# A change to a kernel

A Trainium2 kernel in Tile for eight cores. Each change is traced through the code before it is run; then its result is given, and at the end why.

## The inputs

From the reference program:

~~~python
D_MODEL = 1024
BATCH = 1
SEQ = 256
DEPTH = 2
HEAD_DIM = 64
A_HEADS = D_MODEL // HEAD_DIM
A_CONFIGS = ((128, 1), (512, 4), (2048, 16))
N_A_GROUPS = len(A_CONFIGS)
B_Q_HEADS = D_MODEL // HEAD_DIM
B_KV_HEADS = 2
B_GROUP = B_Q_HEADS // B_KV_HEADS
B_WINDOW = 128
BLOCK = 128
D_FF = 2816
N_EXPERTS = 8
TOP_K = 2
D_EXPERT = 3584
PLE_DIM = 256
ROPE_THETA = 10000.0
EPS = 1e-6
NEG_INF = -1e30
N_A_LAYERS = (DEPTH + 1) // 2
N_B_LAYERS = DEPTH // 2
N_DENSE = (DEPTH + 1) // 2
N_MOE = DEPTH // 2
kernel_name = "yoco_dilated_swa_sink_moe_ple"
_drawn_inputs = setup_float32
def setup_float32(seed: int = 0) -> dict:
    key = jax.random.key(0)
    ks = iter(jax.random.split(key, 32))
    f32 = jnp.float32
    def w(shape, fan_in):
        return jax.random.normal(next(ks), shape, f32) * (fan_in ** -0.5)
    def gain(shape):
        return 1.0 + 0.05 * jax.random.normal(next(ks), shape, f32)
    qkv_cols = N_A_GROUPS * 3 * A_HEADS * HEAD_DIM
    return {
        "x": jax.random.normal(next(ks), (BATCH, SEQ, D_MODEL), f32),
        "p": jax.random.normal(next(ks), (DEPTH, BATCH, SEQ, PLE_DIM), f32),
        "attn_norm": gain((DEPTH, D_MODEL)),
        "ffn_norm": gain((DEPTH, D_MODEL)),
        "a_w_qkv": w((N_A_LAYERS, D_MODEL, qkv_cols), D_MODEL),
        "a_w_o": w((N_A_LAYERS, A_HEADS * HEAD_DIM, D_MODEL), A_HEADS * HEAD_DIM),
        "kv_norm": gain((D_MODEL,)),
        "kv_w": w((D_MODEL, 2 * B_KV_HEADS * HEAD_DIM), D_MODEL),
        "b_w_q": w((N_B_LAYERS, D_MODEL, B_Q_HEADS * HEAD_DIM), D_MODEL),
        "b_sinks": jax.random.normal(next(ks), (N_B_LAYERS, B_Q_HEADS), f32),
        "b_w_o": w((N_B_LAYERS, B_Q_HEADS * HEAD_DIM, D_MODEL), B_Q_HEADS * HEAD_DIM),
        "dense_w1": w((N_DENSE, D_MODEL, D_FF), D_MODEL),
        "dense_w3": w((N_DENSE, D_MODEL, D_FF), D_MODEL),
        "dense_w2": w((N_DENSE, D_FF, D_MODEL), D_FF),
        "moe_router": w((N_MOE, D_MODEL, N_EXPERTS), D_MODEL),
        "moe_w1": w((N_MOE, N_EXPERTS, D_MODEL, D_EXPERT), D_MODEL),
        "moe_w3": w((N_MOE, N_EXPERTS, D_MODEL, D_EXPERT), D_MODEL),
        "moe_w2": w((N_MOE, N_EXPERTS, D_EXPERT, D_MODEL), D_EXPERT),
        "ple_norm": gain((DEPTH, D_MODEL)),
        "ple_w_gate": w((DEPTH, D_MODEL, D_MODEL), D_MODEL),
        "ple_w_proj": w((DEPTH, PLE_DIM, D_MODEL), PLE_DIM),
        "final_norm": gain((D_MODEL,)),
    }
def setup_float32(seed=0):
    import zlib
    import numpy as np
    out = dict(_drawn_inputs(seed))
    spreads = {}
    factors = {'kv_norm': 2.892, 'b_sinks': 2.8, 'ple_norm': 2.959}
    for name, (base, spread) in spreads.items():
        noise = np.random.default_rng([zlib.crc32(name.encode()), seed]).standard_normal(out[name].shape)
        drawn = base * np.exp(spread * noise) if base else spread * noise
        out[name] = __import__('jax').numpy.asarray(drawn.astype(out[name].dtype))
    for name, factor in factors.items():
        out[name] = (out[name] * factor).astype(out[name].dtype)
    return out
def setup_inputs():
    return {k: jnp.asarray(v).astype(jnp.bfloat16) for k, v in setup_float32(0).items()}
~~~

## The kernel

This version passes the check below. Parts that the changes do not touch are left out, as marked.

~~~python
import contextlib
import ml_dtypes
import numpy as np
import concourse.bass as bass
from concourse import mybir
ALU = mybir.AluOpType
AF = mybir.ActivationFunctionType
AX = mybir.AxisListType
BF = mybir.dt.bfloat16
F16 = mybir.dt.float16
F32 = mybir.dt.float32
U32 = mybir.dt.uint32
GROUPS = [list(range(8))]
ALL = ("core_a", "core_b", "hbm")
DILS = (1, 4, 16)
CAP = 96
def input_shard_spec():
    return {
        "p": (None, None, ALL, None),
        "a_w_o": (None, ALL, None),
        "b_w_q": (None, None, ALL),
        "b_sinks": (None, ALL),
# ... lines 23 to 30 left out
def _constants(nc):
    q = np.arange(128)[:, None]
    k = np.arange(128)[None, :]
    neg = -1e30
    diag = [np.where((k <= q) & ((q - k) % d == 0), 0.0, neg) for d in DILS]
    prev = [np.where(((q + 128 - k) % d == 0) & ((q + 128 - k) // d <= 128), 0.0, neg) for d in DILS]
    swa = [np.where(k <= q, 0.0, neg), np.where(q + 128 - k <= 127, 0.0, neg), np.where(k <= q, 0.0, neg)]
    cb = np.concatenate([np.eye(128), *diag, *prev, *swa], axis=1).astype(ml_dtypes.bfloat16)
    perm = np.zeros((128, 128))
    for m in range(128):
        perm[(m // 64) * 64 + (m % 64 + 32) % 64, m] = 1.0
    tri = (np.arange(128)[:, None] < np.arange(128)[None, :]).astype(np.float64)
    inv = 1.0 / (10000.0 ** (np.arange(32, dtype=np.float32) / 32))
    ang = np.arange(256, dtype=np.float32)[None, :] * inv[:, None].astype(np.float32)
    cos = np.tile(np.cos(ang), (4, 1))
    sin = np.tile(np.concatenate([-np.sin(ang), np.sin(ang)], axis=0), (2, 1))
    sl = np.arange(CAP)
    iota = np.concatenate([sl, sl[:32], sl[32:64], sl[32:64], sl[64:], sl[64:]])
    iota = np.tile(iota[None, :], (128, 1))
    c16 = np.concatenate([np.eye(128), perm, tri, np.ones((128, 128)), cos, sin, iota], axis=1).astype(np.float16)
    blk = (np.arange(128)[:, None] % 32 == np.arange(128)[None, :] % 32).astype(np.float32)
    c32 = np.concatenate([blk, np.full((128, 32), -0.5, np.float32)], axis=1).astype(np.float32)
    return nc.inline_tensor(cb, name="kcb"), nc.inline_tensor(c16, name="kc16"), nc.inline_tensor(c32, name="kc32")
def kernel(tc, ins, outs):
    nc = tc.nc
    with contextlib.ExitStack() as es:
        es.enter_context(tc.manual_schedule())
        _body(tc, nc, ins, outs[0], es)
def _body(tc, nc, ins, out, es):
    V, S_, G, T, SY = nc.vector, nc.scalar, nc.gpsimd, nc.tensor, nc.sync
    W = es.enter_context(tc.sbuf_pool(name="big", bufs=1))
    P = es.enter_context(tc.sbuf_pool(name="gen", bufs=1))
    P2 = es.enter_context(tc.psum_pool(name="p2", bufs=2))
    P1 = es.enter_context(tc.psum_pool(name="p1", bufs=2))
    def bank2():
        return P2.tile([128, 2, 512], F32, tag="S1", name="S1")
    turn = [0]
    def bank(dt=F32, tag="R"):
        if tag == "S0":
            tag = "S0" + "ab"[turn[0] % 2]
            turn[0] += 1
        return P1.tile([128, 512 if dt == F32 else 1024], dt, tag=tag, name=tag, bufs=2 if tag == "R" else 1)
    CH, NCH, EBASE = 4096, 42, 14 * 4096
    ZB, ZD = 105984, 149504
    zones = {"a": [EBASE, ZB], "b": [ZB, ZD], "d": [ZD, NCH * CH]}
    def early(shape, dt, name, zone="a"):
        size = (int(np.prod(shape[1:])) * mybir.dt.size(dt) + 31) // 32 * 32
        z = zones[zone]
        t = W.tile(shape, dt, name=name, offset=z[0])
        z[0] += size
        assert z[0] <= z[1], (name, zones)
        return t
    DEPTH = 3
    paced = []
    def ld(out, in_):
        i = SY.dma_start(out=out, in_=in_)
        if len(paced) >= DEPTH:
            tc.add_manual_dep(i.ins, paced[-DEPTH].ins.name,
                              mybir.DependencyInfo(mybir.DependencyClass.Sync, mybir.DependencyReason.DATA), reason="pace")
        paced.append(i)
        return i
    W1, W3, W2 = [], [], []
    src1 = ins["moe_w1"][0, 0].rearrange("(k p) f -> p k f", p=128)
    src3 = ins["moe_w3"][0, 0].rearrange("(k p) f -> p k f", p=128)
    src2 = ins["moe_w2"][0, 0].rearrange("(f p) d -> p f d", p=128)
    nch = [0]
    def load_moe(limit):
        while nch[0] < NCH and (nch[0] + 1) * CH <= limit:
            i = nch[0]
            nch[0] += 1
            if i < 28:
                j = i // 2
                w, src, dst = (W3, src3, "W3") if i % 2 else (W1, src1, "W1")
                t = W.tile([128, 8, 256], BF, name=f"{dst}_{j}", offset=i * CH)
                for k in range(0, 8, 4):
                    ld(t[:, k : k + 4, :], src[:, k : k + 4, 256 * j : 256 * j + 256])
            else:
                j = i - 28
                w = W2
                t = W.tile([128, 2, 1024], BF, name=f"W2_{j}", offset=i * CH)
                for k in range(2):
                    ld(t[:, k, :], src2[:, 2 * j + k, :])
            w.append(t)
    kcb, kc16, kc32 = _constants(nc)
    xf = ins["x"][0]
    xa = early([128, 2, 1024], BF, "xa")
    for t in range(2):
        S_.dma_start(out=xa[:, t, :], in_=xf[128 * t : 128 * t + 128, :])
    cid = P.tile([128, 256], F16, name="cid")
    c16 = P.tile([128, 2 * 128 + 3 * 256], F16, name="c16")
    c32 = P.tile([128, 160], F32, name="c32")
    graw = early([64, 128], BF, "graw")
    zero = P.tile([128, 512], F16, name="zero", tag="rcv0", bufs=1)
    V.memset(zero[:], 0.0)
    SY.dma_start(out=cid[:], in_=kc16[:, 0:256])
    pid = SY.partition_id()
    for nm, r, m in (("attn_norm", 0, 16), ("ffn_norm", 16, 16), ("ple_norm", 32, 16)):
        G.dma_start(out=graw[r : r + m, :], in_=ins[nm][:, :].rearrange("l (k p) -> (l k) p", p=128))
    G.dma_start(out=graw[48:56, :], in_=ins["kv_norm"][:].rearrange("(k p) -> k p", p=128))
    S_.dma_start(out=c32[:], in_=kc32[:, :])
    S_.dma_start(out=c16[:], in_=kc16[:, 256:1280])
    id16, perm = cid[:, 0:128], cid[:, 128:256]
    tri, ones = c16[:, 0:128], c16[:, 128:256]
    cosT, sinT, iota = (c16[:, 256 + 256 * i : 512 + 256 * i] for i in range(3))
    blk, mhalf = c32[:, 0:128], c32[:, 128:160]
    cb = early([128, 128 * 10], BF, "cb", zone="d")
    idb = cb[:, 0:128]
    mdiag, mprev, mswa = (cb[:, 128 + 384 * i : 512 + 384 * i] for i in range(3))
    wq = ins["a_w_qkv"][0].rearrange("(k p) (g c) -> p k g c", p=128, c=1024)
    wqkv = [None] * 9
    for n, (g, t) in enumerate([(g, t) for g in range(3) for t in range(2)] + [(g, 2) for g in range(3)]):
        w = early([128, 8, 128], BF, f"wqkv{g}{t}")
        SY.dma_start(out=w[:], in_=wq[:, :, 3 * g + t, bass.ds(pid * 128, 128)])
        wqkv[3 * g + t] = w
        if n == 1:
            SY.dma_start(out=cb[:], in_=kcb[:, :])
    wo = early([128, 1024], BF, "wo", zone="b")
    SY.dma_start(out=wo[:], in_=ins["a_w_o"][0])
    xr = P.tile([128, 256], BF, name="xr")
    for c in range(4):
        SY.dma_start(out=xr[32 * c : 32 * c + 32, :], in_=xf[bass.ds(pid * 32, 32), 256 * c : 256 * c + 256])
    dw1 = early([128, 8, 352], BF, "dw1", zone="b")
    dw3 = early([128, 8, 352], BF, "dw3", zone="b")
    for k in range(0, 8, 4):
        for w, nm in ((dw1, "dense_w1"), (dw3, "dense_w3")):
            ld(w[:, k : k + 4, :], ins[nm][0].rearrange("(k p) f -> p k f", p=128)[:, k : k + 4, :])
    dw2 = early([128, 3, 1024], BF, "dw2", zone="b")
    ld(dw2[:, 0:2, :], ins["dense_w2"][0][0:256, :].rearrange("(k p) f -> p k f", p=128))
    ld(dw2[0:96, 2, :], ins["dense_w2"][0][256:352, :])
    prs = [early([32, 256], BF, f"pr{l}", zone="b") for l in range(2)]
    wp0 = early([128, 2, 1024], BF, "wp0", zone="b")
    ld(wp0[:], ins["ple_w_proj"][0].rearrange("(k p) f -> p k f", p=128))
    wg0 = early([128, 8, 1024], BF, "wg0", zone="b")
    for k in range(8):
        ld(wg0[:, k, :], ins["ple_w_gate"][0][128 * k : 128 * k + 128, :])
    bwq = early([128, 8, 128], BF, "bwq", zone="d")
    ld(bwq[:], ins["b_w_q"][0].rearrange("(k p) f -> p k f", p=128))
    kvw = early([128, 8, 128], BF, "kvw", zone="d")
    kvsrc = ins["kv_w"].rearrange("(k p) (j f) -> p k j f", p=128, j=2)
    for j in range(2):
        ld(kvw[:, :, 64 * j : 64 * j + 64], kvsrc[:, :, j, bass.ds((pid // 4) * 64, 64)])
    bwo = early([128, 1024], BF, "bwo", zone="d")
    ld(bwo[:], ins["b_w_o"][0])
    rt = P.tile([128, 8, 8], BF, name="rt")
    snk = P.tile([128, 2], BF, name="snk")
    grow = P.tile([128, 2, 256], BF, name="grow")
    load_moe(EBASE)
    wb = P1.tile([128, 512], F32, tag="R", name="R")
    for _ in range(20):
        T.matmul(wb[:], zero[:, 0:128], zero[:], start=True, stop=True)
    nsnk = P.tile([128, 2], F32, name="nsnk")
# ... lines 182 to 185 left out
    st = [P.tile([128, 3], F32, name=f"st{t}") for t in range(2)]
    gT = P.tile([128, 64], F32, name="gT")
    g16 = early([64, 128], F16, "g16")
    S_.activation(junk[:], xa[:, 0, :], AF.Square, accum_out=st[0][:, 0:1])
    V.tensor_tensor_reduce(out=xs[1][:], in0=xa[:, 1, :], in1=xa[:, 1, :], scale=1.0, scalar=0.0,
                           op0=ALU.mult, op1=ALU.add, accum_out=st[1][:, 0:1])
    for t in range(2):
        V.tensor_scalar(st[t][:, 1:2], st[t][:, 0:1], 1.0 / 1024, 1e-6, ALU.mult, ALU.add)
        G.tensor_tensor(st[t][:, 2:3], st[t][:, 1:2], mhalf[:, 0:1], ALU.pow)
    for l in range(2):
        G.dma_start(out=prs[l][:], in_=ins["p"][l, 0])
    G.dma_start(out=rt[:], in_=ins["moe_router"][0].rearrange("(k p) f -> p k f", p=128))
    G.dma_start(out=snk[:], in_=ins["b_sinks"][0:1, :].to_broadcast([128, 2]))
    for i, src in enumerate((ins["ffn_norm"][1:2, :], ins["final_norm"].rearrange("(o f) -> o f", o=1))):
        for c in range(4):
            G.dma_start(out=grow[32 * c : 32 * c + 32, i, :], in_=src[:, 256 * c : 256 * c + 256].to_broadcast([32, 256]))
    V.tensor_copy(out=g16[0:56], in_=graw[0:56])
    for t in range(2):
        V.tensor_scalar(xs[t][:], xa[:, t, :], st[t][:, 2:3], None, ALU.mult)
    b = bank(F16)
    T.transpose(b[:, 0:56], g16[0:56], id16[0:56, 0:56])
    V.tensor_copy(out=gT[:, 0:56], in_=b[:, 0:56])
    gv = gT[:].rearrange("p (n k) -> p n k", k=8)
    gA0, gA1, gF0, gF1, gP0, gP1, gKV = (gv[:, i, :] for i in range(7))
    for t in range(2):
        b, b2 = bank(F16), bank(F16, tag="S0")
        for k in range(8):
            T.transpose(b[:, 128 * k : 128 * k + 128] if k < 5 else b2[:, 128 * k - 640 : 128 * k - 512],
                        xs[t][:, 128 * k : 128 * k + 128], id16)
        cols = slice(128 * t, 128 * t + 128)
        V.tensor_tensor(hA[:, :, cols], b[:, 0:640].rearrange("p (k c) -> p k c", k=5),
                        gA0[:, 0:5].unsqueeze(2).to_broadcast([128, 5, 128]), ALU.mult)
        for k in range(3):
            S_.activation(hB[:, k, cols], b2[:, 128 * k : 128 * k + 128], AF.Copy, scale=gA0[:, 5 + k : 6 + k])
    def h0(k, cols):
        return hA[:, k, cols] if k < 5 else hB[:, k - 5, cols]
    def warm(n):
        b = bank()
        for _ in range(n):
            T.matmul(b[:], id16, c16[:, 0:512], start=True, stop=True)
    def rope_raw(b, scale):
        raw = P.tile([128, 256], F16, name="rraw", tag="rraw", bufs=2)
        S_.activation(raw[:], b[:, 0:256], AF.Copy, scale=scale)
        return raw
    def rope_mix(b, raw, scale, name, zone):
        T.matmul(b[:, 256:512], perm, raw[:], start=True, stop=True)
        t1 = P.tile([128, 256], F16, name="rt1", tag="rt1", bufs=1)
        t2 = P.tile([128, 256], F16, name="rt2", tag="rt2", bufs=1)
        V.tensor_tensor(t1[:], raw[:], cosT, ALU.mult)
        V.tensor_tensor(t2[:], b[:, 256:512], sinT, ALU.mult)
        o = early([128, 256], F16, name, zone=zone)
        V.tensor_tensor(o[:], t1[:], t2[:], ALU.add)
        return o
    ncoll = [0]
    def coll(dsts):
        ncoll[0] += 1
        return tc.collective(replica_groups=GROUPS, shared_outs=[d[:] for d in dsts], sems=len(dsts), stream=f"s{ncoll[0]}")
    def split_reduce(mms, res, name, scale=1.0, idle=0, more=None):
        snds = [P.tile([128, 8, 128], F16, name=f"snd{h}", tag=f"snd{h}", bufs=1) for h in range(2)]
        rcvs = [P.tile([128, 8, 128], F16, name=f"rcv{h}", tag=f"rcv{h}", bufs=1) for h in range(2)]
        with coll(rcvs) as cc:
            per = [[mms(s, c) for c in range(4)] for s in range(8)]
            nk = max(len(p) for p in per[0])
            accs = [[bank(tag=t) for t in ("R", "S0")] for _ in range(2)]
            groups = [(h, q) for h in range(2) for q in range(2)]
            for k, h, q in ([(k, *hq) for k in range(nk - 1) for hq in groups] + [(nk - 1, *hq) for hq in groups]):
                for s in range(4 * q, 4 * q + 4):
                    for c in range(4):
                        if k < len(per[s][c]):
                            lt, w = per[s][c][k]
                            T.matmul(accs[h][q][32 * c : 32 * c + 32, 128 * (s % 4) : 128 * (s % 4) + 128], lt,
                                     w[:, 128 * h : 128 * h + 128], start=(k == 0 and s % 4 == 0),
                                     stop=(k == len(per[s][c]) - 1), tile_position=(0, 32 * c), skip_group_check=True)
                if k == nk - 1:
                    dst = snds[h][:, 4 * q : 4 * q + 4].rearrange("p s f -> p (s f)")
                    if q == 0:
                        V.tensor_scalar(dst, accs[h][q][:], scale, None, ALU.mult)
                    else:
                        S_.activation(dst, accs[h][q][:], AF.Copy, scale=scale)
            if more:
                more(snds)
            for h in range(2):
                inc = cc.remote_dma_broadcast_einops(rcvs[h][:], snds[h][:], remote_sem=cc.sems[h], rearrange="R p S f -> S p R f")
                cc.wait_inc(cc.sems[h], inc, acquire=[rcvs[h][:]])
        if idle:
            warm(idle)
        b = bank()
        o = P.tile([128, 256], F32, name=name, tag="xrow", bufs=2)
        for h in range(2):
            for r in range(8):
                T.matmul(b[:, 128 * h : 128 * h + 128], id16, rcvs[h][:, r, :], start=(r == 0), stop=(r == 7))
        V.tensor_tensor(o[:], b[:, 0:256], res, ALU.add)
        return o
    def row_rstd(xrow):
        sq = P.tile([128, 256], F32, name="sq", tag="sq", bufs=1)
        s4 = P.tile([128, 4], F32, name="s4r", tag="s4r", bufs=2)
        S_.activation(sq[:], xrow[:], AF.Square, accum_out=s4[:, 0:1])
        b = bank(tag="S0")
        T.matmul(b[:, 0:1], blk, s4[:, 0:1], start=True, stop=True)
        S_.activation(s4[:, 1:2], b[:, 0:1], AF.Copy, scale=1.0 / 1024, bias=1e-6)
        G.tensor_tensor(s4[:, 2:3], s4[:, 1:2], mhalf[:, 0:1], ALU.pow)
        return s4[:, 2:3]
    def row_bc(rs):
        b = bank(tag="S0")
        T.matmul(b[:, 0:32], rs[0:32].to_broadcast([32, 128]), blk[0:32, 0:32], start=True, stop=True)
        return b
    def norm_T(xrow, gain):
        xh = P.tile([128, 256], F16, name="xh", tag="xh", bufs=1)
        V.tensor_copy(out=xh[:], in_=xrow[:])
# ... lines 295 to 300 left out
        tg = P.tile([128, 8, 32], F16, name="tg", tag="tg", bufs=1)
# ... lines 302 to 308 left out
        hl = P.tile([128, 8, 32], F16, name="hl", tag="hl", bufs=2)
        V.tensor_tensor(hl[:], tg[:], rb[:, 0:32].unsqueeze(1).to_broadcast([128, 8, 32]), ALU.mult)
        return hl, rs
    def norm_gather(xrow, gain, idle=0):
        hT = P.tile([128, 8, 8, 32], F16, name="hT", tag="hT", bufs=1)
        with coll([hT]) as cc:
            hl, _ = norm_T(xrow, gain)
            inc = cc.remote_dma_broadcast_einops(hT[:], hl[:], remote_sem=cc.sems[0], repeat="R p k t -> S p R k t")
            cc.wait_inc(cc.sems[0], inc, acquire=[hT[:]])
        if idle:
            warm(idle)
        return hT
# ... lines 321 to 326 left out
    mxs = P.tile([128, 4, 3], F32, name="mxs")
    mx = P.tile([128, 4], F32, name="mx")
    den = P.tile([128, 4], F32, name="den")
    rden = P.tile([128, 4], F32, name="rden")
    qk = {}
    def strip(g, t):
        b = bank(tag="S0b" if (2 * g + t) % 3 == 2 else "R")
        for k in range(8):
            T.matmul(b[:, 0:256], wqkv[3 * g + t][:, k, :], h0(k, slice(0, 256)), start=(k == 0), stop=(k == 7))
        sc = 0.125 if t == 0 else 1.0
        raw = rope_raw(b, sc)
        return lambda: qk.__setitem__((g, t), rope_mix(b, raw, sc, f"qk{g}{t}", "a"))
    def scores(g):
        qT, kT = qk[g, 0], qk[g, 1]
        for h in range(2):
            hs = slice(64 * h, 64 * h + 64)
            cols = slice(128 * g, 128 * g + 128)
            kw = dict(start=False, stop=True, skip_group_check=True)
            if h == 0:
                T.matmul(s0[h][:, cols], qT[hs, 0:128], kT[hs, 0:128], **kw)
            T.matmul(s1[h][:, 0, cols], qT[hs, 128:256], kT[hs, 0:128], **kw)
            T.matmul(s1[h][:, 1, cols], qT[hs, 128:256], kT[hs, 128:256], **kw)
    def maxes(g, h):
        cols = slice(128 * g, 128 * g + 128)
        if h == 0:
            V.reduce_max(mxs[:, 0, g : g + 1], s0[0][:, cols], AX.X, negate=True)
        elif g == 2:
            for i in range(3):
                V.reduce_max(mxs[:, 2, i : i + 1], s0[1][:, 128 * i : 128 * i + 128], AX.X, negate=True)
        V.reduce_max(mxs[:, 2 * h + 1, g : g + 1], s1[h][:, :, cols], AX.XY, negate=True)
# ... lines 357 to 368 left out
    s0.append(bank(tag="S0b"))
# ... lines 370 to 374 left out
    def vstrip_mm(g):
        b = bank()
        for t in range(2):
            for k in range(8):
                T.matmul(b[:, 128 * t : 128 * t + 128], h0(k, slice(128 * t, 128 * t + 128)), wqkv[3 * g + 2][:, k, :],
                         start=(k == 0), stop=(k == 7))
        return b
    def vstrip_out(g, b):
        v = early([128, 2, 128], F16, f"v{g}")
        V.tensor_copy(out=v[:].rearrange("p a b -> p (a b)"), in_=b[:, 0:256])
        vg.append(v)
# ... lines 386 to 409 left out
        V.tensor_copy(out=pt0[h][:], in_=b[:, 0:384])
# ... lines 411 to 417 left out
        (V.tensor_copy(out=pt1[h][:, 1], in_=b[:, 0:384]) if h == 0 else S_.activation(pt1[h][:, 1], b[:, 0:384], AF.Copy))
# ... lines 419 to 430 left out
    V.tensor_copy(out=oT[:], in_=ob[:, 0:256])
# ... lines 432 to 434 left out
    def ple_proj(l, wp):
        pT = pTs[l]
        b = bank()
        for k in range(2):
            for c in range(4):
                T.matmul(b[32 * c : 32 * c + 32, 0:256], pT[:, k, :], wp[:, k, 256 * c : 256 * c + 256],
                         start=(k == 0), stop=(k == 1), tile_position=(0, 32 * c))
        pj = P.tile([128, 256], F32, name="pj", tag="pj", bufs=1)
        V.tensor_scalar(pj[:], b[:, 0:256], 0.5, None, ALU.mult)
        return pj
    def ple(xrow, gain, wg, pj, name):
        hl, _ = norm_T(xrow, gain)
        b = bank()
        for k in range(8):
            for c in range(4):
                T.matmul(b[32 * c : 32 * c + 32, 0:256], hl[:, k, :], wg[:, k, 256 * c : 256 * c + 256],
                         start=(k == 0), stop=(k == 7), tile_position=(0, 32 * c))
        th = P.tile([128, 256], F32, name="th", tag="sq", bufs=1)
        S_.activation(th[:], b[:, 0:256], AF.Tanh, scale=0.5)
        V.scalar_tensor_tensor(th[:], th[:], 1.0, pj[:], ALU.add, ALU.mult)
        o = P.tile([128, 256], F32, name=name, tag="xrow", bufs=2)
        V.tensor_tensor(o[:], xrow[:], th[:], ALU.add)
        return o
    hT = norm_gather(x1, gF0, idle=6)
    aT = early([128, 3, 256], F16, "aT", zone="b")
    for f in range(3):
        n = min(128, 352 - 128 * f)
        b = bank2()[:, 0, :]
        for i, w in enumerate((dw1, dw3)):
            for k in range(8):
                T.matmul(b[0:n, 256 * i : 256 * i + 256], w[:, k, 128 * f : 128 * f + n], hT[:, :, k, :], start=(k == 0), stop=(k == 7))
        th = P.tile([128, 256], F32, name="fth", tag="eth", bufs=2)
        S_.activation(th[0:n, :], b[0:n, 0:256], AF.Tanh, scale=0.5)
        V.scalar_tensor_tensor(th[0:n, :], th[0:n, :], 1.0, b[0:n, 0:256], ALU.add, ALU.mult)
        V.tensor_tensor(aT[0:n, f, :], th[0:n, :], b[0:n, 256:512], ALU.mult)
    pTs = []
    for l in range(2):
        p16 = early([32, 256], F16, f"p16{l}", zone="b")
        V.tensor_copy(out=p16[:], in_=prs[l][:])
        b = bank(F16)
        for k in range(2):
            T.transpose(b[:, 32 * k : 32 * k + 32], p16[:, 128 * k : 128 * k + 128], id16[0:32, 0:32])
        pT = P.tile([128, 2, 32], F16, name=f"pT{l}")
        V.tensor_copy(out=pT[:].rearrange("p a b -> p (a b)"), in_=b[:, 0:64])
        pTs.append(pT)
    pj = ple_proj(0, wp0)
    def ffn_mms(s, c):
        return [(aT[0 : min(128, 352 - 128 * k), k, 32 * s : 32 * s + 32],
                 dw2[0 : min(128, 352 - 128 * k), k, 256 * c : 256 * c + 256]) for k in range(3)]
    x2 = split_reduce(ffn_mms, x1[:], "x2", scale=0.5, idle=6)
    x3 = ple(x2, gP0, wg0, pj, "x3")
    load_moe(ZD)
# ... lines 487 to 492 left out
    G.tensor_tensor(wv1[:], kvw[:, :, 64:128], gKV.unsqueeze(2).to_broadcast([128, 8, 64]), ALU.mult)
    hT = norm_gather(x3, None, idle=6)
    sa = [bank(tag="S0") for _ in range(2)]
    for h in range(2):
        T.matmul(sa[h][:, 0:384], idb, mswa, start=True, stop=False, skip_group_check=True)
    mixes = []
    for i, w in enumerate((wk1, wq1)):
        b = bank()
        for k in range(8):
            T.matmul(b[:, 0:256], w[:, k, :], hT[:, :, k, :], start=(k == 0), stop=(k == 7))
        mixes.append((b, rope_raw(b, 0.125 if i else 1.0)))
    kT = rope_mix(*mixes[0], 1.0, "qk10", "d")
    qT = rope_mix(*mixes[1], 0.125, "qk11", "d")
# ... lines 506 to 508 left out
    vT = early([64, 256], F16, "vT", zone="d")
    S_.activation(vT[:], a[0:64, 0, 0:256], AF.Copy)
    blocks = ((0, 0), (1, 0), (1, 1))
    for h in range(2):
        hs = slice(64 * h, 64 * h + 64)
        for i, (tq, tk) in enumerate(blocks):
            T.matmul(sa[h][:, 128 * i : 128 * i + 128], qT[hs, 128 * tq : 128 * tq + 128], kT[hs, 128 * tk : 128 * tk + 128],
                     start=False, stop=True, skip_group_check=True)
    b = bank(F16)
    for t in range(2):
        T.transpose(b[:, 64 * t : 64 * t + 64], vT[:, 128 * t : 128 * t + 128], id16[0:64, 0:64])
    pP = [early([128, 384], F16, f"pP{h}", zone="d") for h in range(2)]
    pT1 = [early([128, 384], F16, f"pT1{h}", zone="d") for h in range(2)]
    dns = []
    for h in range(2):
        m3 = P.tile([128, 3], F32, name=f"m3{h}")
        nm = P.tile([128, 2], F32, name=f"nm{h}")
        sk = P.tile([128, 2], F32, name=f"sk{h}")
        dn = P.tile([128, 2], F32, name=f"dn{h}")
# ... lines 528 to 530 left out
        V.tensor_tensor(sk[:], nm[:], nsnk[:, h : h + 1].to_broadcast([128, 2]), ALU.subtract)
        S_.activation(pP[h][:, 0:128], sa[h][:, 0:128], AF.Exp, bias=nm[:, 0:1], accum_out=dn[:, 0:1])
        S_.activation(pP[h][:, 128:384], sa[h][:, 128:384], AF.Exp, bias=nm[:, 1:2], accum_out=dn[:, 1:2])
        S_.activation(sk[:], sk[:], AF.Exp)
        dns.append((dn, sk))
    v1 = early([128, 2, 64], F16, "v1", zone="d")
    V.tensor_copy(out=v1[:].rearrange("p a b -> p (a b)"), in_=b[:, 0:128])
    pts = []
    for h in range(2):
        dn, sk = dns[h]
        V.tensor_tensor(dn[:], dn[:], sk[:], ALU.add)
        V.reciprocal(dn[:], dn[:])
        dgs = []
        for t in range(2):
            d = early([128, 128], F16, f"dh{h}{t}", zone="d")
            V.tensor_scalar(d[:], id16, dn[:, t : t + 1], None, ALU.mult)
            dgs.append(d)
        a = bank2()
        for i, (tq, tk) in enumerate(blocks):
            T.matmul(a[:, 0, 128 * i : 128 * i + 128], pP[h][:, 128 * i : 128 * i + 128], dgs[tq][:], start=True, stop=True)
        S_.activation(pT1[h][:], a[:, 0, 0:384], AF.Copy)
    ob = bank()
    for h in range(2):
# ... lines 554 to 558 left out
    V.tensor_copy(out=oT1[:], in_=ob[:, 0:256])
    x4 = split_reduce(lambda s, c: [(oT1[:, 32 * s : 32 * s + 32], bwo[:, 256 * c : 256 * c + 256])], x3[:], "x4", idle=6)
    load_moe(NCH * CH)
    hrows = P.tile([128, 2, 1024], F16, name="hrows", tag="hT", bufs=1)
    hr4 = P.tile([128, 256], F16, name="hr4", tag="hr4", bufs=1)
    with coll([hrows]) as cc:
        V.tensor_tensor(hr4[:], x4[:], grow[:, 0, :], ALU.mult)
        hl4, rs4 = norm_T(x4, gF1)
        inc = 0
        for h in range(2):
# ... lines 569 to 572 left out
    gown = P.tile([128, 2, 2], F32, name="gown")
    b = bank(tag="S0")
    for k in range(8):
        T.matmul(b[0:32, 0:8], hl4[:, k, :], rt[:, k, :], start=(k == 0), stop=(k == 7))
    lg = P.tile([32, 8], F32, name="lg")
    v8 = P.tile([32, 8], F32, name="v8")
    i8 = P.tile([32, 8], U32, name="i8")
    if8 = P.tile([32, 8], F32, name="if8")
    w2 = P.tile([32, 4], F32, name="w2")
    gates = P.tile([32, 8, 2], F32, name="gates")
    oh = P.tile([32, 8], F32, name="oh")
    V.tensor_copy(out=lg[:], in_=b[0:32, 0:8])
    V.max(v8[:], lg[:])
    V.tensor_tensor(w2[:, 0:1], v8[:, 0:1], v8[:, 1:2], ALU.subtract)
    S_.activation(w2[:, 1:2], w2[:, 0:1], AF.Tanh, scale=0.5)
    V.max_index(i8[:], v8[:], lg[:])
    V.tensor_copy(out=if8[:], in_=i8[:])
    V.tensor_copy(out=gates[:, :, 1], in_=rs4[0:32].to_broadcast([32, 8]))
    V.tensor_scalar(w2[:, 2:3], w2[:, 1:2], 0.5, 0.5, ALU.mult, ALU.add)
    V.tensor_scalar(w2[:, 3:4], w2[:, 1:2], -0.5, 0.5, ALU.mult, ALU.add)
    V.tensor_scalar(oh[:], iota[0:32, 0:8], if8[:, 0:1], w2[:, 2:3], ALU.is_equal, ALU.mult)
    V.tensor_scalar(gates[:, :, 0], iota[0:32, 0:8], if8[:, 1:2], w2[:, 3:4], ALU.is_equal, ALU.mult)
    V.tensor_tensor(gates[:, :, 0], gates[:, :, 0], oh[:], ALU.add)
    with coll([gown]) as cc:
        inc = 0
# ... lines 598 to 602 left out
    sel = P.tile([128, 2], F16, name="sel")
    sw = P.tile([128, 2], F32, name="sw")
    pos = P.tile([128, 2], F32, name="pos")
# ... lines 606 to 608 left out
    T.matmul(b[:, 0:1], tri, sel[:, 0:1], start=True, stop=True)
    T.matmul(b[:, 1:2], tri, sel[:, 1:2], start=True, stop=False)
    T.matmul(b[:, 1:2], ones, sel[:, 0:1], start=False, stop=True)
    V.tensor_copy(out=pos[:], in_=b[:, 0:2])
    T.matmul(b[0:1, 2:3], sel[:, 0:1], ones[:, 0:1], start=True, stop=False)
    T.matmul(b[0:1, 2:3], sel[:, 1:2], ones[:, 0:1], start=False, stop=True)
    cnt = P.tile([1, 1], mybir.dt.int32, name="cnt")
    pm = P.tile([128, 2, CAP], F16, name="pm", tag="rt1", bufs=1)
    for h in range(2):
        V.tensor_scalar(pm[:, h, :], iota[:, 0:CAP], pos[:, h : h + 1], sw[:, h : h + 1], ALU.is_equal, ALU.mult)
    xb = [bank(), bank(tag="S0")]
    xg = P.tile([128, 8, CAP], F16, name="xg", tag="xg", bufs=1)
    for k in range(8):
        for h in range(2):
            T.matmul(xb[k // 4][:, CAP * (k % 4) : CAP * (k % 4) + CAP], hrows[:, h, 128 * k : 128 * k + 128], pm[:, h, :],
                     start=(h == 0), stop=(h == 1))
    V.tensor_copy(out=xg[:, 0:4].rearrange("p k c -> p (k c)"), in_=xb[0][:, 0 : 4 * CAP])
    S_.activation(xg[:, 4:8].rearrange("p k c -> p (k c)"), xb[1][:, 0 : 4 * CAP], AF.Copy)
    ae = P.tile([128, 28, CAP], F16, name="ae", tag="ae", bufs=1)
    def hidden(f2):
        b = bank(tag="R" if f2 % 2 else "S0")
        bv = b[:, 0 : 4 * CAP].rearrange("p (f i c) -> p f i c", f=2, i=2)
        for f in range(2):
            for i, w in enumerate((W1, W3)):
                for k in range(8):
                    T.matmul(bv[:, f, i], w[f2][:, k, 128 * f : 128 * f + 128], xg[:, k, :], start=(k == 0), stop=(k == 7))
        th = P.tile([128, 2, CAP], F32, name="eth", tag="eth", bufs=2)
        S_.activation(th[:], bv[:, :, 0], AF.Tanh, scale=0.5)
        V.scalar_tensor_tensor(th[:], th[:], 1.0, bv[:, :, 0], ALU.add, ALU.mult)
        V.tensor_tensor(ae[:, 2 * f2 : 2 * f2 + 2, :], th[:], bv[:, :, 1], ALU.mult)
    V.tensor_copy(out=cnt[:], in_=b[0:1, 2:3])
    hidden(0)
    gm = P.tile([128, 2, 256], F16, name="gm", tag="sq", bufs=1)
    for h in range(2):
        V.tensor_scalar(gm[:, h, :], iota, pos[:, h : h + 1], gown[:, h, 0:1], ALU.is_equal, ALU.mult)
    b = bank(F16)
    for i in range(2):
        for h in range(2):
            T.transpose(b[:, 256 * i + 128 * h : 256 * i + 128 * h + 128], gm[:, h, 128 * i : 128 * i + 128], id16)
    gx = P.tile([128, 3, 256], F16, name="gx")
    G.memset(gx[:], 0.0)
    def gcopy(i, half, ps):
        V.tensor_copy(out=gx[ps, i].rearrange("p (s h q) -> p s h q", h=2, q=16),
                      in_=b[ps, 256 * half : 256 * half + 256].rearrange("p (h s q) -> p s h q", h=2, q=16))
    gcopy(0, 0, slice(0, 96))
    gcopy(1, 0, slice(96, 128))
    gcopy(2, 1, slice(0, 128))
    for f2 in range(1, 14):
        hidden(f2)
    ya, yb = bank(), bank()
    for f in range(28):
        for c, (g, n) in enumerate(((0, 0), (1, 0), (2, 0), (0, 1))):
            T.matmul(ya[32 * c : 32 * c + 32, :], ae[:, f, 32 * g : 32 * g + 32], W2[f // 2][:, f % 2, 512 * n : 512 * n + 512],
                     start=(f == 0), stop=(f == 27), tile_position=(0, 32 * c))
        if f % 2:
            for c in range(4):
                g, ff = 1 + c // 2, f - 1 + c % 2
                T.matmul(yb[32 * c : 32 * c + 32, :], ae[:, ff, 32 * g : 32 * g + 32], W2[f // 2][:, ff % 2, 512:1024],
                         start=(f == 1), stop=(f == 27), tile_position=(0, 32 * c))
    yA = P.tile([128, 512], F16, name="yA")
    yB = P.tile([128, 512], F16, name="yB")
    V.tensor_scalar(yA[:], ya[:], 0.5, None, ALU.mult)
    S_.activation(yB[:], yb[:], AF.Copy, scale=0.5)
    wx = W.tile([128, 10240], BF, name="wx", offset=0)
    wg1 = wx[:, 0:8192].rearrange("p (k f) -> p k f", k=8)
    wp1 = wx[:, 8192:10240].rearrange("p (k f) -> p k f", k=2)
    def load_ple1(put):
        put(wp1, ins["ple_w_proj"][1].rearrange("(k p) f -> p k f", p=128))
        for k in range(8):
            put(wg1[:, k, :], ins["ple_w_gate"][1][128 * k : 128 * k + 128, :])
    load_ple1(ld)
    n_tok = nc.values_load(cnt[0:1, 0:1], engines=[mybir.EngineType.PE, mybir.EngineType.Activation, mybir.EngineType.DVE,
                                                   mybir.EngineType.SP], min_val=0, max_val=256)
    def overflow(snds):
        N = 80
        with tc.If(n_tok > CAP, preferred_fallthrough_block=False):
            w1v, w3v = list(W1), list(W3)
            over = []
            for n in range(5):
                lst, src, f2 = (w3v, src3, n // 2) if n % 2 else (w1v, src1, n // 2)
                v = wx[:, 2048 * n : 2048 * n + 2048].rearrange("p (k f) -> p k f", k=8)
                SY.dma_start(out=v, in_=src[:, :, 256 * f2 : 256 * f2 + 256])
                lst[f2] = v
            for grp in range(2):
                ps2 = P.tile([128, 2], F32, name="ps2", tag="ps2", bufs=1)
                V.tensor_scalar(ps2[:], pos[:], float(-(CAP + N * grp)), None, ALU.add)
                for h in range(2):
                    V.tensor_scalar(pm[:, h, 0:N], iota[:, 0:N], ps2[:, h : h + 1], sw[:, h : h + 1], ALU.is_equal, ALU.mult)
                    V.tensor_scalar(gm[:, h, 0:N], iota[:, 0:N], ps2[:, h : h + 1], gown[:, h, 0:1], ALU.is_equal, ALU.mult)
                for half in range(2):
                    b = bank()
                    for k in range(4):
                        for h in range(2):
                            kk = 4 * half + k
                            T.matmul(b[:, N * k : N * k + N], hrows[:, h, 128 * kk : 128 * kk + 128], pm[:, h, 0:N],
                                     start=(h == 0), stop=(h == 1))
                    V.tensor_copy(out=xg[:, 4 * half : 4 * half + 4, 0:N], in_=b[:, 0 : 4 * N].rearrange("p (k c) -> p k c", k=4))
                b = bank(F16)
                for h in range(2):
                    T.transpose(b[0:N, 128 * h : 128 * h + 128], gm[:, h, 0:N], id16)
                V.tensor_copy(out=gx[0:N, 0].rearrange("p (s h q) -> p s h q", h=2, q=16),
                              in_=b[0:N, 0:256].rearrange("p (h s q) -> p s h q", h=2, q=16))
                for f2 in range(14):
                    b = bank()
                    bv = b[:, 0 : 4 * N].rearrange("p (f i c) -> p f i c", f=2, i=2)
                    for f in range(2):
                        for i, w in enumerate((w1v, w3v)):
                            for k in range(8):
                                T.matmul(bv[:, f, i], w[f2][:, k, 128 * f : 128 * f + 128], xg[:, k, 0:N],
                                         start=(k == 0), stop=(k == 7))
                    th = P.tile([128, 2, CAP], F32, name="eth", tag="eth", bufs=2)
                    S_.activation(th[:, :, 0:N], bv[:, :, 0], AF.Tanh, scale=0.5)
                    V.scalar_tensor_tensor(th[:, :, 0:N], th[:, :, 0:N], 1.0, bv[:, :, 0], ALU.add, ALU.mult)
                    V.tensor_tensor(ae[:, 2 * f2 : 2 * f2 + 2, 0:N], th[:, :, 0:N], bv[:, :, 1], ALU.mult)
                for n, y in enumerate((yA, yB)):
                    b = bank()
                    for f in range(28):
                        T.matmul(b[0:N, :], ae[:, f, 0:N], W2[f // 2][:, f % 2, 512 * n : 512 * n + 512],
                                 start=(f == 0), stop=(f == 27))
                    V.tensor_scalar(y[0:N], b[0:N], 0.5, None, ALU.mult)
                for h in range(2):
                    for q in range(2):
                        b = bank()
                        for s in range(4 * q, 4 * q + 4):
                            for c in range(4):
                                c0 = 256 * (c % 2) + 128 * h
                                T.matmul(b[32 * c : 32 * c + 32, 128 * (s % 4) : 128 * (s % 4) + 128], gx[0:N, 0, 32 * s : 32 * s + 32],
                                         (yA, yB)[c // 2][0:N, c0 : c0 + 128], start=(s % 4 == 0), stop=True,
                                         tile_position=(0, 32 * c), skip_group_check=True)
                        dst = snds[h][:, 4 * q : 4 * q + 4].rearrange("p s f -> p (s f)")
                        V.tensor_tensor(dst, dst, b[:], ALU.add)
            load_ple1(lambda o, i: SY.dma_start(out=o, in_=i))
    def moe_mms(s, c):
        ss = slice(32 * s, 32 * s + 32)
        n, cs = c // 2, slice(256 * (c % 2), 256 * (c % 2) + 256)
        one = [(gx[:, n, ss], yA[:, cs])]
        return one + [(gx[:, 2, ss], yB[:, cs])] if n else one
    x5 = split_reduce(moe_mms, x4[:], "x5", idle=6, more=overflow)
    x6 = ple(x5, gP1, wg1, ple_proj(1, wp1), "x6")
    yall = P.tile([128, 8, 256], BF, name="yall", tag="hT", bufs=1)
    with coll([yall]) as cc:
        rs = row_rstd(x6)
        yo = P.tile([128, 256], BF, name="yo", tag="hr4", bufs=1)
        V.scalar_tensor_tensor(yo[:], x6[:], rs, grow[:, 1, :], ALU.mult, ALU.mult)
        inc = cc.remote_dma_broadcast_einops(yall[:], yo[:], remote_sem=cc.sems[0], repeat="R p f -> S p R f")
        cc.wait_inc(cc.sems[0], inc, acquire=[yall[:]])
    ov = out[0].rearrange("(r t) (c f) -> c t r f", r=8, c=4)
    for c in range(4):
        (SY, S_)[c % 2].dma_start(out=ov[c], in_=yall[32 * c : 32 * c + 32, :, :])
~~~

## The check

Each version is built for the chip and then run in the instruction-level simulator with its race detector on. The run must end, and the outputs must be finite and agree with the reference within bounds. A version can fail by a data race, a semaphore race, a deadlock, NaN or inf, wrong values, a read of memory that it has not written, or a refusal by the build. The simulator fills memory that was never written with NaN and refuses most reads of bytes that still belong to an earlier tile. Tile gives a tile its slot at its first write; tiles of one tag take their slots in the order in which the code first writes them, while other ready work may be reordered; a deadlock over slots is found when the kernel is built. The race detector takes semaphore waits and drains, with what follows from them, as order. Queue order serves between TensorE's matmuls and transposes, except in the row-tile case below; on another engine it does not order a compute instruction's write after an earlier compute instruction's read, whatever the distance. It also counts as data races, when nothing orders them, two engines on one PSUM bank and 32-partition quadrant, reads included; two matmuls from different row tiles of one tiling mode into one bank and quadrant; and two Pool instructions in which different Q7 cores both read or both write the same 16 partitions, the cores being counted from each operand's start partition. A wait on an engine's compute instruction covers its earlier compute instructions. Most reads of SBUF or PSUM bytes last written under another tensor's name are refused, padding included.

## Change 1, to the kernel above

~~~diff
--- before.py
+++ after.py
@@ -89,28 +89,29 @@
                               mybir.DependencyInfo(mybir.DependencyClass.Sync, mybir.DependencyReason.DATA), reason="pace")
         paced.append(i)
         return i
-    W1, W3, W2 = [], [], []
+    W13, W2 = [], []
     src1 = ins["moe_w1"][0, 0].rearrange("(k p) f -> p k f", p=128)
     src3 = ins["moe_w3"][0, 0].rearrange("(k p) f -> p k f", p=128)
     src2 = ins["moe_w2"][0, 0].rearrange("(f p) d -> p f d", p=128)
     nch = [0]
     def load_moe(limit):
-        while nch[0] < NCH and (nch[0] + 1) * CH <= limit:
+        while nch[0] < NCH and (nch[0] + (2 if nch[0] < 28 else 1)) * CH <= limit:
             i = nch[0]
-            nch[0] += 1
             if i < 28:
+                nch[0] += 2
                 j = i // 2
-                w, src, dst = (W3, src3, "W3") if i % 2 else (W1, src1, "W1")
-                t = W.tile([128, 8, 256], BF, name=f"{dst}_{j}", offset=i * CH)
-                for k in range(0, 8, 4):
-                    ld(t[:, k : k + 4, :], src[:, k : k + 4, 256 * j : 256 * j + 256])
+                t = W.tile([128, 2, 8, 256], BF, name=f"W13_{j}", offset=i * CH)
+                for n, src in enumerate((src1, src3)):
+                    for k in range(0, 8, 4):
+                        ld(t[:, n, k : k + 4, :], src[:, k : k + 4, 256 * j : 256 * j + 256])
+                W13.append(t)
             else:
+                nch[0] += 1
                 j = i - 28
-                w = W2
                 t = W.tile([128, 2, 1024], BF, name=f"W2_{j}", offset=i * CH)
                 for k in range(2):
                     ld(t[:, k, :], src2[:, 2 * j + k, :])
-            w.append(t)
+                W2.append(t)
     kcb, kc16, kc32 = _constants(nc)
     xf = ins["x"][0]
     xa = early([128, 2, 1024], BF, "xa")
@@ -624,20 +625,34 @@
                      start=(h == 0), stop=(h == 1))
     V.tensor_copy(out=xg[:, 0:4].rearrange("p k c -> p (k c)"), in_=xb[0][:, 0 : 4 * CAP])
     S_.activation(xg[:, 4:8].rearrange("p k c -> p (k c)"), xb[1][:, 0 : 4 * CAP], AF.Copy)
-    ae = P.tile([128, 28, CAP], F16, name="ae", tag="ae", bufs=1)
-    def hidden(f2):
-        b = bank(tag="R" if f2 % 2 else "S0")
-        bv = b[:, 0 : 4 * CAP].rearrange("p (f i c) -> p f i c", f=2, i=2)
-        for f in range(2):
-            for i, w in enumerate((W1, W3)):
-                for k in range(8):
-                    T.matmul(bv[:, f, i], w[f2][:, k, 128 * f : 128 * f + 128], xg[:, k, :], start=(k == 0), stop=(k == 7))
-        th = P.tile([128, 2, CAP], F32, name="eth", tag="eth", bufs=2)
-        S_.activation(th[:], bv[:, :, 0], AF.Tanh, scale=0.5)
-        V.scalar_tensor_tensor(th[:], th[:], 1.0, bv[:, :, 0], ALU.add, ALU.mult)
-        V.tensor_tensor(ae[:, 2 * f2 : 2 * f2 + 2, :], th[:], bv[:, :, 1], ALU.mult)
+    ae = P.tile([128, 42, 2, 32], F16, name="ae", tag="ae", bufs=1)
+    def hidden(n):
+        w = 256 if n < 10 else 128
+        b = bank()
+        bv = b[:, 0 : 2 * w].rearrange("p (i f) -> p i f", i=2)
+        for k in range(8):
+            for c in range(4):
+                p, f0 = (4 * n + c, 0) if n < 10 else (4 * n + c // 2, 128 * (c % 2))
+                j, g = p // 3, p % 3
+                T.matmul(bv[32 * c : 32 * c + 32], xg[:, k, 32 * g : 32 * g + 32], W13[j][:, :, k, f0 : f0 + w],
+                         start=(k == 0), stop=(k == 7), tile_position=(0, 32 * c))
+        th = P.tile([128, 256], F32, name="eth", tag="eth", bufs=2)
+        a16 = P.tile([128, 256], F16, name="a16", tag="rraw", bufs=2)
+        S_.activation(th[:, 0:w], bv[:, 0], AF.Tanh, scale=0.5)
+        V.scalar_tensor_tensor(th[:, 0:w], th[:, 0:w], 1.0, bv[:, 0], ALU.add, ALU.mult)
+        V.tensor_tensor(a16[:, 0:w], th[:, 0:w], bv[:, 1], ALU.mult)
+        return a16
+    def turned(n, a16):
+        b = bank(F16, tag="S0")
+        for h in range(2 if n < 10 else 1):
+            T.transpose(b[:, 128 * h : 128 * h + 128], a16[:, 128 * h : 128 * h + 128], id16)
+        if n < 10:
+            S_.activation(ae[:, 4 * n : 4 * n + 4].rearrange("p c h t -> p h c t"),
+                          b[:, 0:256].rearrange("p (h c t) -> p h c t", h=2, c=4), AF.Copy)
+        else:
+            V.tensor_copy(out=ae[:, 40:42].rearrange("p c h t -> p (c h t)"), in_=b[:, 0:128])
     V.tensor_copy(out=cnt[:], in_=b[0:1, 2:3])
-    hidden(0)
+    a16 = [hidden(0)]
     gm = P.tile([128, 2, 256], F16, name="gm", tag="sq", bufs=1)
     for h in range(2):
         V.tensor_scalar(gm[:, h, :], iota, pos[:, h : h + 1], gown[:, h, 0:1], ALU.is_equal, ALU.mult)
@@ -653,23 +668,26 @@
     gcopy(0, 0, slice(0, 96))
     gcopy(1, 0, slice(96, 128))
     gcopy(2, 1, slice(0, 128))
-    for f2 in range(1, 14):
-        hidden(f2)
+    for n in range(1, 11):
+        a16.append(hidden(n))
+        turned(n - 1, a16[n - 1])
     ya, yb = bank(), bank()
     for f in range(28):
         for c, (g, n) in enumerate(((0, 0), (1, 0), (2, 0), (0, 1))):
-            T.matmul(ya[32 * c : 32 * c + 32, :], ae[:, f, 32 * g : 32 * g + 32], W2[f // 2][:, f % 2, 512 * n : 512 * n + 512],
+            T.matmul(ya[32 * c : 32 * c + 32, :], ae[:, 3 * (f // 2) + g, f % 2, :], W2[f // 2][:, f % 2, 512 * n : 512 * n + 512],
                      start=(f == 0), stop=(f == 27), tile_position=(0, 32 * c))
         if f % 2:
             for c in range(4):
                 g, ff = 1 + c // 2, f - 1 + c % 2
-                T.matmul(yb[32 * c : 32 * c + 32, :], ae[:, ff, 32 * g : 32 * g + 32], W2[f // 2][:, ff % 2, 512:1024],
+                T.matmul(yb[32 * c : 32 * c + 32, :], ae[:, 3 * (f // 2) + g, ff % 2, :], W2[f // 2][:, ff % 2, 512:1024],
                          start=(f == 1), stop=(f == 27), tile_position=(0, 32 * c))
+        if f == 5:
+            turned(10, a16[10])
     yA = P.tile([128, 512], F16, name="yA")
     yB = P.tile([128, 512], F16, name="yB")
     V.tensor_scalar(yA[:], ya[:], 0.5, None, ALU.mult)
     S_.activation(yB[:], yb[:], AF.Copy, scale=0.5)
-    wx = W.tile([128, 10240], BF, name="wx", offset=0)
+    wx = W.tile([128, 12288], BF, name="wx", offset=0)
     wg1 = wx[:, 0:8192].rearrange("p (k f) -> p k f", k=8)
     wp1 = wx[:, 8192:10240].rearrange("p (k f) -> p k f", k=2)
     def load_ple1(put):
@@ -682,9 +700,10 @@
     def overflow(snds):
         N = 80
         with tc.If(n_tok > CAP, preferred_fallthrough_block=False):
-            w1v, w3v = list(W1), list(W3)
+            w1v, w3v = [w[:, 0] for w in W13], [w[:, 1] for w in W13]
+            ao = ae[:].rearrange("p a h t -> p (a h t)").rearrange("p (f c) -> p f c", c=96)
             over = []
-            for n in range(5):
+            for n in range(6):
                 lst, src, f2 = (w3v, src3, n // 2) if n % 2 else (w1v, src1, n // 2)
                 v = wx[:, 2048 * n : 2048 * n + 2048].rearrange("p (k f) -> p k f", k=8)
                 SY.dma_start(out=v, in_=src[:, :, 256 * f2 : 256 * f2 + 256])
@@ -716,14 +735,14 @@
                             for k in range(8):
                                 T.matmul(bv[:, f, i], w[f2][:, k, 128 * f : 128 * f + 128], xg[:, k, 0:N],
                                          start=(k == 0), stop=(k == 7))
-                    th = P.tile([128, 2, CAP], F32, name="eth", tag="eth", bufs=2)
-                    S_.activation(th[:, :, 0:N], bv[:, :, 0], AF.Tanh, scale=0.5)
-                    V.scalar_tensor_tensor(th[:, :, 0:N], th[:, :, 0:N], 1.0, bv[:, :, 0], ALU.add, ALU.mult)
-                    V.tensor_tensor(ae[:, 2 * f2 : 2 * f2 + 2, 0:N], th[:, :, 0:N], bv[:, :, 1], ALU.mult)
+                    th = P.tile([128, 256], F32, name="eth", tag="eth", bufs=2)[:, 0 : 2 * N].rearrange("p (f c) -> p f c", f=2)
+                    S_.activation(th, bv[:, :, 0], AF.Tanh, scale=0.5)
+                    V.scalar_tensor_tensor(th, th, 1.0, bv[:, :, 0], ALU.add, ALU.mult)
+                    V.tensor_tensor(ao[:, 2 * f2 : 2 * f2 + 2, 0:N], th, bv[:, :, 1], ALU.mult)
                 for n, y in enumerate((yA, yB)):
                     b = bank()
                     for f in range(28):
-                        T.matmul(b[0:N, :], ae[:, f, 0:N], W2[f // 2][:, f % 2, 512 * n : 512 * n + 512],
+                        T.matmul(b[0:N, :], ao[:, f, 0:N], W2[f // 2][:, f % 2, 512 * n : 512 * n + 512],
                                  start=(f == 0), stop=(f == 27))
                     V.tensor_scalar(y[0:N], b[0:N], 0.5, None, ALU.mult)
                 for h in range(2):
@@ -743,7 +762,7 @@
         n, cs = c // 2, slice(256 * (c % 2), 256 * (c % 2) + 256)
         one = [(gx[:, n, ss], yA[:, cs])]
         return one + [(gx[:, 2, ss], yB[:, cs])] if n else one
-    x5 = split_reduce(moe_mms, x4[:], "x5", idle=6, more=overflow)
+    x5 = split_reduce(moe_mms, x4[:], "x5", more=overflow)
     x6 = ple(x5, gP1, wg1, ple_proj(1, wp1), "x6")
     yall = P.tile([128, 8, 256], BF, name="yall", tag="hT", bufs=1)
     with coll([yall]) as cc:
~~~

### Trace

1. Hunks in order.
 - `load_moe`: `W1`/`W3` tiles of 4096 B become `W13` tiles `[128, 2, 8, 256]`; the `nch` stepping and loop guard change.
 - `hidden`/`turned`: token groups become the stationary operand on column tiles. `ae` becomes `[128, 42, 2, 32]`, `a16` uses tag `rraw`, `eth` is `[128, 256]`, the hidden banks use tag R, and the transpose banks use S0.
 - Loop 1..10, with `turned(n - 1)` behind `hidden(n)`; `ae` indices in `ya`/`yb`; `turned(10)` at `f == 5`.
 - `wx` grows to 12288 columns.
 - `overflow`: `w1v`/`w3v` views, `ao` view, six reloads, `th` view.
 - `idle=6` is dropped for `x5`.

2. Loader. A `W13` tile has 2*8*256*2 = 8192 B = 2 CH per partition, and `i` runs 0, 2, ..., 26. With limit EBASE = 14 CH, `nch` = 12 gives 14 <= 14 and a load; `nch` = 14 gives 16 and a stop. Seven pairs fill 0..57344. With limit ZD = 149504 (36.5 CH), pairs go to 28, then singles to 36; 37 CH = 151552 exceeds the limit. The last call takes 36..41. At these three limits the stopping points are the old ones, and the DMA order is the old one (W1_j, then W3_j). Does a pair reach early tiles that its halves did not? `W13_12` covers 98304..106496, the union of the former two. The call still follows `x3`, past the printed uses of zones a and b, and ends below ZD. Closed.

3. Hidden indices. For `n` = 0, p = 0..3: (j,g) = (0,0),(0,1),(0,2),(1,0). For `n` = 5, p = 20..23: (6,2),(7,0),(7,1),(7,2). For `n` = 9, p = 36..39: (12,0),(12,1),(12,2),(13,0). For `n` = 10, c//2 gives p = 40, 40, 41, 41: (13,1) and (13,2), with f0 = 0, 128, 0, 128. All 42 pairs are covered once, and `n` = 10 covers both feature halves.

4. Matmul shapes. The stationary operand `xg[:, k, 32g:32g+32]` is 128 by 32; the moving operand `W13[j][:, :, k, f0:f0+w]` is [128, 2, 256], 512 columns (256 for `n` = 10). The output `bv[32c:32c+32]` is [32, 2, w], 512 fp32, exactly one bank. Can the four `start=(k == 0)` groups clear one another? The Trainium skill's PSUM page limits the clearing to the bank times the written quadrants; each c owns one quadrant. All four use row position 0 with K = 128, so no two row tiles share a bank. The F16 stationary with BF16 moving mix also occurs in the `ya` products.

5. Elementwise part. ACT reads `bv[:, 0]`; the `V.scalar_tensor_tensor` needs its result `th` and reads the same bank; the multiply takes `bv[:, 1]`. Each VectorE instruction has one PSUM input. Could ACT and DVE meet in the bank? `th` makes the DVE read follow the tanh. `a16[:, 0:w]` is written on all 128 partitions, since c = 0..3 fill them; for `n` = 10 only columns 0..127 are written, and `turned` reads only h = 0.

6. Transpose placement. For `n` < 10, block h gives rows = feature 128h + row, columns = (c, t). The ACT copy puts that into `ae[:, 4n + c, h, t]`; both views are [128, 2, 4, 32], three free dims. For `n` = 10, c = 2*(p - 40) + f0/128, so (c t) is already (pair, half, token), matching `ae[:, 40:42]` flattened to 128. The F16 transposes start on 4-byte boundaries with even runs, so the two-slot writing of transposes lands as addressed; they do not accumulate.

7. Consumers. `ya` reads `ae[:, 3*(f//2)+g, f%2, :]` against rows 128f of `W2`: pair j = f//2, half f%2, agreed. In `yb`, f is odd and `ff` is f-1 or f, so ff//2 = f//2 holds. First reads: f = 0, 1 need pairs 0..2 (`turned(0)`); f = 24 needs pairs 36..38 and f = 26 needs 39..41. `turned(9)` is written in trip n = 10, `turned(10)` after f = 5, well before f = 26. No unwritten `ae` byte is read. The transpose between the `ya` matmuls uses an S0 bank, so it cannot clear the `ya`/`yb` bits.

8. Slots. Is there a cycle? R has two slots: `hidden(n+1)` needs that of `hidden(n-1)`, freed by a VectorE multiply that depends only on earlier matmuls. The gm bank lies between `hidden(0)` and `hidden(1)`; its gcopies precede `hidden(2)`. `hidden(0)` now takes R; the count bank `b` is read by the `cnt` copy just before. (Its allocation is in left-out lines, but that copy precedes `hidden(0)` either way.) `ya` and `yb` take the slots of `hidden(9)` and `hidden(10)`. `a16(n+1)` reuses `a16(n-1)`, freed by the transposes of `turned(n-1)`, which PE meets before matmuls of `n+1`. S0a and S0b alternate: 11 takes instead of 7, the same parity. No cycle appears.

9. `wx`. 12288*2 = 24576 B = exactly `W13_0..2`. Those are read for p <= 8, thus n <= 2, before the first write in `load_ple1`. The overflow path reloads n = 0..5: n = 4 puts W1 of f2 = 2 at 8192..10240, n = 5 puts W3 of f2 = 2 at 10240..12288. Does anything still read `W13_0..2` afterwards? `lst[f2] = v` replaces all six entries; making the views issues no instruction. Columns 10240..12288 are read only there, after the DMA. `load_ple1` then restores the other columns.

10. Overflow views. 42*2*32 = 2688 = 28*96, so `ao` is [128, 28, 96] over the same tensor; columns 0..79 are written for every f2 before the second-layer matmuls read them. `th` is 2N = 160 of 256 columns, shaped [128, 2, 80] like `bv[:, :, 0]`. Closed.

11. Space: `ae` stays 5376 B; `rraw` stays 512 B; `eth` already held 1024 B through `fth`. Dropping `idle` removes only matmuls whose bank is never read; the `cc.wait_inc` with `acquire` stays in `split_reduce`.

12. Weighing. `input_shard_spec` and part of `norm_T` are left out, as are the lines before the selection matmuls; the diff alters none of them. The riskiest access is the second-layer read of `ae[:, 40:42]`, filled last; `if f == 5: turned(10, a16[10])` puts its write ahead of f = 26. The next riskiest is `W13_2` under `wx`, closed by `range(6)` with the wider tile. No fault was found, so a pass is forecast.

Verdict before the run: it passes the check (chance of passing: 89 in 100).

### Result

The version passed the check.

## Why change 1 passed

A near version deadlocked:

~~~text
concourse.bass_interp.DeadlockException: Deadlock detected!
Tile wx_2242 (needed by I-2243, InstDMACopy from kernel.py::86) is waiting for a slot of tag 'offset=0 bytes=20480 bufs=1 align_bytes=32' of pool 'big' (bufs=1); live tiles on the bytes of that tag's free slots: W13_2_195.
If tiles on the same bytes must be live at the same time, give one of them other bytes, for example with offset= or a larger ring window.
Core 0, ins I-2244, InstDMACopy from kernel.py::86 deadlocked waiting for instruction I-2243, InstDMACopy from kernel.py::86 to start in instruction I-2244
[cut]
~~~

From that version to this one:

~~~diff
--- before.py
+++ after.py
@@ -688,5 +688,5 @@
     V.tensor_scalar(yA[:], ya[:], 0.5, None, ALU.mult)
     S_.activation(yB[:], yb[:], AF.Copy, scale=0.5)
-    wx = W.tile([128, 10240], BF, name="wx", offset=0)
+    wx = W.tile([128, 12288], BF, name="wx", offset=0)
     wg1 = wx[:, 0:8192].rearrange("p (k f) -> p k f", k=8)
     wp1 = wx[:, 8192:10240].rearrange("p (k f) -> p k f", k=2)
@@ -704,5 +704,5 @@
             ao = ae[:].rearrange("p a h t -> p (a h t)").rearrange("p (f c) -> p f c", c=96)
             over = []
-            for n in range(5):
+            for n in range(6):
                 lst, src, f2 = (w3v, src3, n // 2) if n % 2 else (w1v, src1, n // 2)
                 v = wx[:, 2048 * n : 2048 * n + 2048].rearrange("p (k f) -> p k f", k=8)
~~~

The place that could break is `wx`, laid at offset 0 over weight tiles still needed in `overflow`. Tile gives `wx` its bytes at its first write, in `load_ple1(ld)`, and only once every tile written earlier on those bytes has had its last use. That rule comes from the stated check and the message.

With 10240 columns, `wx` is 20480 B. In the kernel before the change that was five 4096 B tiles exactly, and `range(5)` reloaded those five. The merged `W13` tiles are 8192 B, so 20480 B ends halfway through `W13_2` (16384 to 24576). The near version's five reloads stop at W1 of f2 = 2. `w3v[2]` stays `w[:, 1]` of `W13_2`, read by overflow matmuls written after the loads into `wx`. Matmuls written ahead of them, those of f2 = 0 and 1, read `wx` views, so `wx` waits for `W13_2` while `W13_2`'s last reader comes after `wx`. The message names this pair: `wx_2242` waits, `W13_2_195` is live. I-2243 is likely the first `load_ple1` transfer.

In the passing version `range(6)` also replaces `w3v[2]`, so no matmul after the first `wx` write reads `W13_0` to `W13_2`. The width 12288 gives the sixth view its columns 10240 to 12288 and makes `wx` 24576 B, three whole tiles.

On a chip. No chip run of this version is shown, and a pass in the simulator leaves that open.

The trace in hindsight. The forecast was right. Step 9 decided it: it recounted 12288*2 = 24576 B as `W13_0..2`, asked whether anything still reads those tiles, and closed that with `lst[f2] = v` over six entries. The near version's deadlock is what appears when one of the six is missing. Step 12 ranked the `ae[:, 40:42]` read above this place, though it named `W13_2` under `wx` next, with its closing lines.

Step 8 met left-out lines at the count bank's allocation and leaned on the printed `cnt` copy. The pass settles for the simulator its doubt about slot cycles and step 7's doubt about unwritten `ae` bytes.

To carry over. When tiles are merged into larger ones and a later tile is laid over their bytes, recount which whole tiles it now touches, and check that no code after its first write still reads any part of them, conditional code included.
